# A change to a kernel

A Trainium2 kernel in Tile. Each change is traced through the code before it is run; then its result is given, and at the end why.

## The reference

~~~python
import jax, jax.numpy as jnp
from jax import lax
import numpy as np
D_MODEL = 1024
BATCH = 1
SEQ = 2048
DEPTH = 1
GRID_W = 64
N_HEADS = 8
N_KV_HEADS = 2
HEAD_DIM = 64
GQA_GROUP = N_HEADS // N_KV_HEADS
ATTN_WIDTH = N_HEADS * HEAD_DIM
KV_WIDTH = N_KV_HEADS * HEAD_DIM
LRU_WIDTH = D_MODEL - ATTN_WIDTH
LRU_BLOCKS = 8
LRU_BLOCK = LRU_WIDTH // LRU_BLOCKS
LRU_C = 8.0
LRU_CONV_W = 4
D_FF = 3 * D_MODEL
FFN_CONV_W = 3
Q_BLOCK = 128
ROPE_THETA = 10000.0
EPS = 1e-6
IN_WIDTH = ATTN_WIDTH + 2 * KV_WIDTH + 2 * LRU_WIDTH
kernel_name = "hymba_attn_rglru_convffn_encoder"
def rms_norm(x, g):
    xf = x.astype(jnp.float32)
    y = xf * lax.rsqrt(jnp.mean(xf * xf, axis=-1, keepdims=True) + EPS)
    return (y * g.astype(jnp.float32)).astype(x.dtype)
def depthwise_conv(x, w, b, left, right):
    y = lax.conv_general_dilated(
        x, w[:, None, :].astype(x.dtype), window_strides=(1,), padding=[(left, right)],
        dimension_numbers=("NWC", "WIO", "NWC"), feature_group_count=x.shape[-1])
    return y + b.astype(x.dtype)
def rope_1d(x, pos):
    d = x.shape[-1]
    inv_freq = 1.0 / (ROPE_THETA ** (jnp.arange(0, d, 2, dtype=jnp.float32) / d))
    ang = pos.astype(jnp.float32)[:, None] * inv_freq[None, :]
    cos = jnp.cos(ang)[None, :, None, :]
    sin = jnp.sin(ang)[None, :, None, :]
    xf = x.astype(jnp.float32)
    x1, x2 = xf[..., : d // 2], xf[..., d // 2:]
    return jnp.concatenate([x1 * cos - x2 * sin, x2 * cos + x1 * sin], axis=-1).astype(x.dtype)
def axial_rope(x, row, col):
    half = x.shape[-1] // 2
    return jnp.concatenate([rope_1d(x[..., :half], row), rope_1d(x[..., half:], col)], axis=-1)
def block_attention(q, k, v):
    B, S = q.shape[0], q.shape[1]
    nb = S // Q_BLOCK
    qg = q.reshape(B, nb, Q_BLOCK, N_KV_HEADS, GQA_GROUP, HEAD_DIM).transpose(1, 0, 2, 3, 4, 5)
    def one_block(qb):
        s = jnp.einsum("bqkgd,bskd->bkgqs", qb, k).astype(jnp.float32)
        p = jax.nn.softmax(s, axis=-1).astype(v.dtype)
        return jnp.einsum("bkgqs,bskd->bqkgd", p, v)
    o = lax.map(one_block, qg)
    return o.transpose(1, 0, 2, 3, 4, 5).reshape(B, S, ATTN_WIDTH)
def _linear_combine(left, right):
    a1, b1 = left
    a2, b2 = right
    return a1 * a2, a2 * b1 + b2
def rg_lru(xc, wa, ba, wx, bx, lam, reverse):
    B, S, _ = xc.shape
    xf = xc.astype(jnp.float32)
    xb = xf.reshape(B, S, LRU_BLOCKS, LRU_BLOCK)
    r = jax.nn.sigmoid(jnp.einsum("bshi,hij->bshj", xb, wa.astype(jnp.float32)) + ba.astype(jnp.float32))
    i = jax.nn.sigmoid(jnp.einsum("bshi,hij->bshj", xb, wx.astype(jnp.float32)) + bx.astype(jnp.float32))
    r = r.reshape(B, S, LRU_WIDTH)
    i = i.reshape(B, S, LRU_WIDTH)
    log_a = LRU_C * r * jax.nn.log_sigmoid(lam.astype(jnp.float32))
    a = jnp.exp(log_a)
    mult = jnp.sqrt(-jnp.expm1(2.0 * log_a))
    start = S - 1 if reverse else 0
    mult = jnp.where((jnp.arange(S) == start)[None, :, None], 1.0, mult)
    b = mult * i * xf
    _, h = lax.associative_scan(_linear_combine, (a, b), reverse=reverse, axis=1)
    return h
def setup_inputs(seed: int = 0) -> dict:
    key = jax.random.key(seed)
    ks = jax.random.split(key, 32)
    f32 = jnp.float32
    def nrm(k, shape, scale):
        return jax.random.normal(k, shape, f32) * scale
    def gain(k, shape):
        return 1.0 + 0.02 * jax.random.normal(k, shape, f32)
    def lam_init(k):
        u = jax.random.uniform(k, (DEPTH, LRU_WIDTH), f32, 0.9, 0.999)
        a = u ** (1.0 / LRU_C)
        return jnp.log(a) - jnp.log1p(-a)
    L = DEPTH
    return {
        "x": jax.random.normal(ks[0], (BATCH, SEQ, D_MODEL), f32),
        "norm1_g": gain(ks[1], (L, D_MODEL)),
        "w_in": nrm(ks[2], (L, D_MODEL, IN_WIDTH), D_MODEL ** -0.5),
        "q_norm_g": gain(ks[3], (L, HEAD_DIM)),
        "k_norm_g": gain(ks[4], (L, HEAD_DIM)),
        "lru_conv_w": nrm(ks[5], (L, LRU_CONV_W, LRU_WIDTH), LRU_CONV_W ** -0.5),
        "lru_conv_b": nrm(ks[6], (L, LRU_WIDTH), 0.01),
        "wa_f": nrm(ks[7], (L, LRU_BLOCKS, LRU_BLOCK, LRU_BLOCK), LRU_BLOCK ** -0.5),
        "ba_f": nrm(ks[8], (L, LRU_BLOCKS, LRU_BLOCK), 0.01),
        "wx_f": nrm(ks[9], (L, LRU_BLOCKS, LRU_BLOCK, LRU_BLOCK), LRU_BLOCK ** -0.5),
        "bx_f": nrm(ks[10], (L, LRU_BLOCKS, LRU_BLOCK), 0.01),
        "lam_f": lam_init(ks[11]),
        "wa_b": nrm(ks[12], (L, LRU_BLOCKS, LRU_BLOCK, LRU_BLOCK), LRU_BLOCK ** -0.5),
        "ba_b": nrm(ks[13], (L, LRU_BLOCKS, LRU_BLOCK), 0.01),
        "wx_b": nrm(ks[14], (L, LRU_BLOCKS, LRU_BLOCK, LRU_BLOCK), LRU_BLOCK ** -0.5),
        "bx_b": nrm(ks[15], (L, LRU_BLOCKS, LRU_BLOCK), 0.01),
        "lam_b": lam_init(ks[16]),
        "w_out": nrm(ks[17], (L, D_MODEL, D_MODEL), D_MODEL ** -0.5),
        "norm2_g": gain(ks[18], (L, D_MODEL)),
        "w_up": nrm(ks[19], (L, D_MODEL, 2 * D_FF), D_MODEL ** -0.5),
        "up_conv_w": nrm(ks[20], (L, FFN_CONV_W, 2 * D_FF), FFN_CONV_W ** -0.5),
        "up_conv_b": nrm(ks[21], (L, 2 * D_FF), 0.01),
        "w_down": nrm(ks[22], (L, D_FF, D_MODEL), D_FF ** -0.5),
        "final_g": gain(ks[23], (D_MODEL,)),
    }
def reference(x, norm1_g, w_in, q_norm_g, k_norm_g, lru_conv_w, lru_conv_b,
              wa_f, ba_f, wx_f, bx_f, lam_f, wa_b, ba_b, wx_b, bx_b, lam_b,
              w_out, norm2_g, w_up, up_conv_w, up_conv_b, w_down, final_g):
    B, S, _ = x.shape
    rows = S // GRID_W
    row = jnp.repeat(jnp.arange(rows, dtype=jnp.int32), GRID_W)
    col = jnp.tile(jnp.arange(GRID_W, dtype=jnp.int32), rows)
    splits = [ATTN_WIDTH, ATTN_WIDTH + KV_WIDTH, ATTN_WIDTH + 2 * KV_WIDTH,
              ATTN_WIDTH + 2 * KV_WIDTH + LRU_WIDTH]
    for l in range(DEPTH):
        h = rms_norm(x, norm1_g[l])
        z = h @ w_in[l]
        q, k, v, xr, yr = jnp.split(z, splits, axis=-1)
        q = rms_norm(q.reshape(B, S, N_HEADS, HEAD_DIM), q_norm_g[l])
        k = rms_norm(k.reshape(B, S, N_KV_HEADS, HEAD_DIM), k_norm_g[l])
        q = axial_rope(q, row, col) * (HEAD_DIM ** -0.5)
        k = axial_rope(k, row, col)
        v = v.reshape(B, S, N_KV_HEADS, HEAD_DIM)
        attn_out = block_attention(q, k, v)
        xc = depthwise_conv(xr, lru_conv_w[l], lru_conv_b[l], 2, 1)
        h_fwd = rg_lru(xc, wa_f[l], ba_f[l], wx_f[l], bx_f[l], lam_f[l], False)
        h_bwd = rg_lru(xc, wa_b[l], ba_b[l], wx_b[l], bx_b[l], lam_b[l], True)
        lru_out = ((h_fwd + h_bwd) * jax.nn.gelu(yr.astype(jnp.float32))).astype(x.dtype)
        mixed = jnp.concatenate([attn_out, lru_out], axis=-1) @ w_out[l]
        x = x + mixed
        h = rms_norm(x, norm2_g[l])
        u = depthwise_conv(h @ w_up[l], up_conv_w[l], up_conv_b[l], 1, 1)
        gate, val = jnp.split(u, 2, axis=-1)
        x = x + (jax.nn.gelu(gate) * val) @ w_down[l]
    return rms_norm(x, final_g)
_drawn_inputs = setup_inputs
def setup_inputs(seed=0):
    import zlib
    import numpy as np
    out = dict(_drawn_inputs(seed))
    spreads = {}
    factors = {'norm1_g': 4.126,
     'q_norm_g': 8.0,
     'k_norm_g': 8.0,
     'ba_f': 43.027,
     'bx_f': 40.27,
     'ba_b': 47.772,
     'bx_b': 43.629,
     'norm2_g': 11.763,
     'up_conv_b': 22.38,
     'final_g': 8.447}
    for name, (base, spread) in spreads.items():
        noise = np.random.default_rng([zlib.crc32(name.encode()), seed]).standard_normal(out[name].shape)
        drawn = base * np.exp(spread * noise) if base else spread * noise
        out[name] = __import__('jax').numpy.asarray(drawn.astype(out[name].dtype))
    for name, factor in factors.items():
        out[name] = (out[name] * factor).astype(out[name].dtype)
    return out
~~~

## The kernel

This version passes the check below. Parts that the changes do not touch are left out, as marked.

~~~python
import math
from contextlib import ExitStack
import numpy as np
import concourse.bass as bass
import concourse.tile as tile
from concourse import mybir
from concourse._compat import with_exitstack
F32 = mybir.dt.float32
F32R = mybir.dt.float32r
BF16 = mybir.dt.bfloat16
I32 = mybir.dt.int32
AF = mybir.ActivationFunctionType
# ... lines 13 to 18 left out
KT = 8
NB = 4
# ... lines 21 to 23 left out
CT = 4
# ... lines 25 to 27 left out
NU = NB * H
# ... lines 29 to 32 left out
def advance(g, n):
    for _ in range(n):
        next(g, None)
def tail_part(g, n):
    for _ in range(n):
        next(g, None)
# ... lines 39 to 42 left out
def run_all(*streams):
    live = [[g, 0, n] for g, n in streams if g is not None]
    while live:
        live.sort(key=lambda s: (s[1] + 1) / s[2])
        s = live[0]
        try:
            next(s[0])
# ... lines 50 to 52 left out
def weave(main, n, *sides):
    done = [0] * len(sides)
    for i in range(n):
        next(main, None)
        for j, (g, c, a, z) in enumerate(sides):
            due = min(c, max(0, -(-c * (i + 1 - a) // (z - a))))
            advance(g, due - done[j])
            done[j] = max(due, done[j])
    for _ in main:
        pass
@with_exitstack
def block_kernel(ctx, tc, x, g1, wqkv, wxy, qkg, rope, cw, cb, wg, bg, lam, w_out, g2,
                 w_up, ucw, ucb, w_down, gf, ident, out):
    nc = tc.nc
    ACT, DVE, POOL, PE, SP = nc.scalar, nc.vector, nc.gpsimd, nc.tensor, nc.sync
# ... lines 68 to 75 left out
    qhi_d = [dram.tile([H * HD, 512], F32R, name=f"qhi_d{c}") for c in range(NB)]
    qlo_d = [dram.tile([H * HD, 512], F32R, name=f"qlo_d{c}") for c in range(NB)]
    khi_d = [dram.tile([128, 512], F32R, name=f"khi_d{c}") for c in range(NB)]
    klo_d = [dram.tile([128, 512], F32R, name=f"klo_d{c}") for c in range(NB)]
    v_d = [dram.tile([128, 4, KV, 128], F32R, name=f"v_d{c}") for c in range(NB)]
    lru_d = [dram.tile([128, 4, S], F32, name=f"lru_d{ct}") for ct in range(CT)]
    o_d = [dram.tile([4, 128, 512], F32, name=f"o_d{c}") for c in range(NB)]
    sig_d = dram.tile([NB * 4, 2, 512], F32, name="sig_d")
    rin_d = dram.tile([NB * 4, 2, 512], F32, name="rin_d")
    last_d = dram.tile([2, 192, 512], F32, name="last_d")
    mx_d = [dram.tile([1, 512], F32R, name=f"mx_d{i}") for i in range(2)]
    x1_d = [dram.tile([4, 128, D], F32, name=f"x1_d{c}") for c in range(NB)]
# ... lines 88 to 112 left out
                PE.transpose(tp[:, r * 128:(r + 1) * 128], src[r][:, k * 128:(k + 1) * 128], idn)
            hi, lo, done = dst(k)
            if e_hi is ACT:
                ACT.activation(out=hi, in_=tp, func=AF.Copy, scale=g[:, k:k + 1])
            else:
                DVE.tensor_scalar(hi, tp, g[:, k:k + 1], None, ALU.mult)
            DVE.scalar_tensor_tensor(out=lo, in0=tp, scalar=g[:, k:k + 1], in1=f32(hi), op0=ALU.mult, op1=ALU.subtract)
            if done:
                done()
            yield
    with tc.manual_schedule():
        idn = load_const("idn", [128, 128], ident)
        g1_s = load_const("g1_s", [128, KT], g1)
        g2_s = load_const("g2_s", [128, KT], g2)
        rstd1 = const.tile([128, 16], F32, name="rstd1")
        edge = const.tile([128, 2 * KT], F32R, name="edge")
        def opener(stack, side="left"):
            def pool(name, bufs, **kw):
                return stack.enter_context(tc.tile_pool(name=name, bufs=bufs, side=side, **kw))
            return pool
        ph1 = ExitStack()
        pool = opener(ph1)
        hp = pool("hp", 9)
        xp = pool("xp", 4)
        ps_t = pool("ps_t", 2, space=PSUM)
        ps_m = pool("ps_m", 4, space=PSUM)
        phr = ExitStack()
        pool = opener(phr, "right")
        ps_g = pool("ps_g", 2, space=PSUM)
        lw = pool("l_w", 1)
        xrp = pool("l_xr", 6)
        t1 = pool("l_t1", 1)
        t2p = pool("l_t2", 2)
        rawp = pool("b_raw", 2)
        phy = ExitStack()
        wyp = opener(phy, "right")("b_wy", 1)
        xt, hT = {}, {}
        def load_x(b):
            xt[b] = []
            for r in range(4):
                t = xp.tile([128, D], F32, tag="x", name="x_t")
                dma(out=t, in_=x[(b * 4 + r) * 128:(b * 4 + r + 1) * 128, :])
                xt[b].append(t)
        def prep(b, first, eng):
            for r0 in (0, 2):
                if first:
                    ss = t2p.tile([128, 2], F32, tag="ss", name="ss")
                    for r in (r0, r0 + 1):
                        junk = t2p.tile([128, D], BF16, tag="gy", name="junk")
                        ACT.activation(out=junk, in_=xt[b][r], func=AF.Square, accum_out=ss[:, r - r0:r - r0 + 1])
                        yield
                    y = rsqrt(t2p, ss, 2, 1.0 / D, "r2")
                    DVE.tensor_copy(rstd1[:, b * 4 + r0:b * 4 + r0 + 2], y)
                for r in (r0, r0 + 1):
                    y = rstd1[:, b * 4 + r:b * 4 + r + 1]
                    if eng is ACT:
                        ACT.activation(out=xt[b][r], in_=xt[b][r], func=AF.Copy, scale=y)
                    else:
                        eng.tensor_scalar(xt[b][r], xt[b][r], y, 1.0, ALU.mult, ALU.mult)
                    yield
        def trans(b, after, e_hi):
            hT[b] = []
            def dst(k):
                p = hpx[-1] if b % 2 == 0 and k < 3 else hp
                hi = p.tile([128, 512], F32R, tag="hi", name="h_hi")
                lo = p.tile([128, 512], F32R, tag="lo", name="h_lo")
                hT[b].append((hi, lo))
                return hi, lo, None
            yield from transposed_split(ps_t, xt.pop(b), g1_s, dst, e_hi)
            if after is not None:
                load_x(after)
        def products(n, mm, done, tg=None, ahead=2):
            if tg is None:
                for i in range(n):
                    for k in range(KT):
                        mm(i, k)
                        if k % 2 and k < KT - 1:
                            yield
                    done(i)
                    yield
# ... lines 193 to 199 stand in the diff
                        if i == n - 1:
                            next(tg, None)
                        yield
            for _ in tg:
                pass
            for i in range(n):
                mm(i, KT - 2)
                mm(i, KT - 1)
                done(i)
                yield
        wg_s = lw.tile([128, 4, CT, 128], F32, name="wg_s")
        bg_s = lw.tile([128, 4, CT], F32, name="bg_s")
        cw_s = lw.tile([128, CT, 4], F32, name="cw_s")
        cb_s = lw.tile([128, CT], F32, name="cb_s")
        lam_s = lw.tile([128, 2 * CT], F32, name="lam_s")
        w8 = lw.tile([128, 2 * CT], F32, name="w8")
        w8n = lw.tile([128, 2 * CT], F32, name="w8n")
        st = lw.tile([128, CT], F32, name="st")
        def decay():
            a1 = t1.tile([128, 2 * CT], F32, name="la")
            y = t1.tile([128, 2 * CT], F32, name="ly")
            z = t1.tile([128, 2 * CT], F32, name="lz")
            q = t1.tile([128, 2 * CT], F32, name="lq")
            DVE.tensor_scalar(a1, lam_s, -1.0, None, ALU.mult)
            DVE.tensor_tensor(out=a1, in0=a1, in1=lam_s, op=ALU.min)
            ACT.activation(out=y, in_=a1, func=AF.Exp)
            DVE.tensor_scalar(z, y, 2.0, None, ALU.add)
            DVE.reciprocal(out=z, in_=z)
            DVE.tensor_tensor(out=z, in0=z, in1=y, op=ALU.mult)
            DVE.tensor_tensor(out=q, in0=z, in1=z, op=ALU.mult)
            DVE.tensor_scalar(y, q, 1.0 / 17, 1.0 / 15, ALU.mult, ALU.add)
            for c in (13, 11, 9, 7, 5, 3, 1):
                DVE.tensor_tensor(out=y, in0=y, in1=q, op=ALU.mult)
                DVE.tensor_scalar(y, y, 1.0 / c, None, ALU.add)
            DVE.tensor_tensor(out=y, in0=y, in1=z, op=ALU.mult)
            DVE.tensor_scalar(a1, lam_s, -1.0, 0.0, ALU.mult, ALU.max)
            DVE.scalar_tensor_tensor(out=y, in0=y, scalar=2.0, in1=a1, op0=ALU.mult, op1=ALU.add)
            DVE.tensor_scalar(w8, y, 8.0, None, ALU.mult)
            DVE.tensor_scalar(w8n, y, -8.0, None, ALU.mult)
        xr = {}
        def lru(s, e, b):
            n = e - s
            o = s - 512 * b + 4
            for c0 in range(0, CT, 2):
                rt, it, us, xcs = {}, {}, {}, {}
                both = [(ct, dr) for ct in (c0, c0 + 1) for dr in range(2)]
                def conv(ct):
                    xc = xcs[ct] = t1.tile([128, 512], F32, tag=f"xc{ct % 2}", name="xc")
                    src = lambda j: xr[b, ct][:, o + j - 2:o + j - 2 + n]
                    POOL.tensor_scalar(xc[:, 0:n], src(0), cw_s[:, ct, 0:1], cb_s[:, ct:ct + 1], ALU.mult, ALU.add)
                    for j in range(1, 4):
                        DVE.scalar_tensor_tensor(out=xc[:, 0:n], in0=src(j), scalar=cw_s[:, ct, j:j + 1],
                                                 in1=xc[:, 0:n], op0=ALU.mult, op1=ALU.add)
                def gate(ct, g):
                    ps = ps_g.tile([128, 512], F32, tag="pg", name="pg")
                    PE.matmul(ps[:, 0:n], lhsT=wg_s[:, g, ct, :], rhs=xcs[ct][:, 0:n], start=True, stop=True)
                    d = t1.tile([128, 512], F32, tag=f"g{g}{ct % 2}", name="gate")
                    ACT.activation(out=d[:, 0:n], in_=ps[:, 0:n], func=AF.Sigmoid, bias=bg_s[:, g, ct:ct + 1])
                    return d
                def decays(ct, dr):
                    r = rt[ct, dr] = gate(ct, 2 * dr)
                    w = dr * CT + ct
                    u = us[ct, dr] = t1.tile([128, 512], F32, tag=f"u{dr}{ct % 2}", name="u")
                    ACT.activation(out=u[:, 0:n], in_=r[:, 0:n], func=AF.Tanh, scale=w8[:, w:w + 1])
                def inputs(ct, dr):
                    d = it[ct, dr] = gate(ct, 2 * dr + 1)
                    POOL.tensor_tensor(out=d[:, 0:n], in0=d[:, 0:n], in1=xcs[ct][:, 0:n], op=ALU.mult)
                def powers(ct, dr):
                    r, u, w = rt[ct, dr], us[ct, dr], dr * CT + ct
                    ACT.activation(out=r[:, 0:n], in_=r[:, 0:n], func=AF.Exp, scale=w8n[:, w:w + 1])
                    sq = t2p.tile([128, 512], F32, tag="sq", name="sq")
                    DVE.tensor_tensor(out=sq[:, 0:n], in0=r[:, 0:n], in1=r[:, 0:n], op=ALU.mult)
                    DVE.scalar_tensor_tensor(out=u[:, 0:n], in0=sq[:, 0:n], scalar=1.0, in1=u[:, 0:n],
                                             op0=ALU.add, op1=ALU.mult)
                def store(ct, dr):
                    u, i = us[ct, dr], it[ct, dr]
                    if dr == 0 and s == 0:
                        DVE.memset(u[:, 0:1], 1.0)
                    if dr == 1 and e == S:
                        DVE.memset(u[:, n - 1:n], 1.0)
                    DVE.tensor_tensor(out=i[:, 0:n], in0=i[:, 0:n], in1=u[:, 0:n], op=ALU.mult)
                    if dr == 0:
                        hf = t2p.tile([128, 512], F32, tag="hf", name="hf")
                        DVE.tensor_tensor_scan(out=hf[:, 0:n], data0=rt[ct, 0][:, 0:n], data1=i[:, 0:n],
                                               initial=0.0 if s == 0 else st[:, ct:ct + 1],
                                               op0=ALU.mult, op1=ALU.add)
                        if e < S:
                            DVE.tensor_copy(st[:, ct:ct + 1], hf[:, n - 1:n])
                        dma(out=lru_d[ct][:, 2, s:e], in_=hf[:, 0:n])
                    else:
                        dma(out=lru_d[ct][:, 0, s:e], in_=rt[ct, 1][:, 0:n])
                        dma(out=lru_d[ct][:, 1, s:e], in_=i[:, 0:n])
# ... lines 292 to 297 stand in the diff
                    inputs(*q)
                    yield
                for q in (0, 2):
# ... lines 301 to 307 stand in the diff
                for q in (0, 2):
                    store(*both[q])
                    store(*both[q + 1])
                    yield
        pieces = {0: [(0, 510)], 1: [(510, 1022)], 2: [(1022, 1534)], 3: [(1534, 1790), (1790, 2048)]}
        def lru_of(b):
            for s, e in pieces[b]:
                yield from lru(s, e, b)
        phx = ExitStack()
        pool = opener(phx)
        wxp = pool("b_wx", 1)
        hpx = [pool("b_hx", 3)]
        gyp = pool("b_gy", 4)
        wx = {}
        def load_w(ct, e_hi=POOL, e_lo=POOL):
            raw = rawp.tile([128, KT, 128], F32, tag="raw", name="raw")
            dma(out=raw, in_=wxy[ct])
            wp = wxp if ct < CT else wyp
            hi = wp.tile([128, KT, 128], F32R, name=f"wx_hi{ct}")
            lo = wp.tile([128, KT, 128], F32R, name=f"wx_lo{ct}")
            split(hi, lo, raw, e_hi, e_lo)
            wx[ct] = hi, lo
        def project(b, ct0):
            ps = {}
            def mm(i, k):
                if i not in ps:
                    ps[i] = ps_m.tile([128, 512], F32, tag="pm", name="pm")
                w_hi, w_lo = wx[ct0 + i]
                hi, lo = hT[b][k]
                for n, (lh, rh) in enumerate(((w_hi, hi), (w_hi, lo), (w_lo, hi))):
                    PE.matmul(ps[i], lhsT=lh[:, k, :], rhs=rh, start=k == 0 and n == 0, stop=k == KT - 1 and n == 2)
            return ps, mm
        def emit_xr(b, tg, ahead=2):
            ps, mm = project(b, 0)
            def done(ct):
                t = xrp.tile([128, 517], F32, tag="xr", name="xr")
                xr[b, ct] = t
                if b == 0:
                    POOL.memset(t[:, 0:4], 0.0)
                else:
                    POOL.tensor_scalar(t[:, 0:4], xr[b - 1, ct][:, 512:516], 1.0, 1.0, ALU.mult, ALU.mult)
                if b == NB - 1:
                    POOL.memset(t[:, 516:517], 0.0)
                ACT.activation(out=t[:, 4:516], in_=ps[ct], func=AF.Copy)
            yield from products(CT, mm, done, tg, ahead)
        def emit_yr(b):
            ps, mm = project(b, CT)
            gy = {}
            def gelu(ct, src):
                ACT.activation(out=gy[ct], in_=src, func=AF.Gelu_apprx_tanh)
                dma(out=lru_d[ct][:, 3, b * 512:(b + 1) * 512], in_=gy[ct])
            def done(ct):
                if b < NB - 1:
                    gy[ct] = gyp.tile([128, 512], F32, tag="gy", name="gy")
                    DVE.tensor_copy(gy[ct], ps[ct])
                    if ct == CT - 1:
                        for c in range(CT):
                            gelu(c, gy[c])
                elif ct % 2:
                    for c in (ct - 1, ct):
                        gy[c] = t2p.tile([128, 512], F32, tag="gy", name="gy")
                        gelu(c, ps[c])
            yield from products(CT, mm, done)
        load_x(0)
        load_w(0, POOL, POOL)
        load_w(1, POOL, POOL)
        for t, src in ((cw_s, cw), (cb_s, cb), (lam_s, lam), (bg_s, bg)):
            dma(out=t, in_=src)
        run_all((prep(0, True, DVE), 8))
        load_w(2, ACT, DVE)
        load_w(3, ACT, DVE)
        dma(out=wg_s, in_=wg)
        for ct in range(CT, 2 * CT):
            load_w(ct)
        decay()
        run_all((emit_xr(0, trans(0, 1, ACT)), 16))
        for b in range(NB - 1):
# ... lines 385 to 391 stand in the diff
        wq_lo = wqp.tile([128, KT, 512], F32R, name="wq_lo")
        def load_wq():
            for k in range(0, KT, 2):
                raw = rawp.tile([128, 2, 512], F32, tag="raw", name="raw")
                dma(out=raw, in_=wqkv[:, k:k + 2, 0:512])
                split(wq_hi[:, k:k + 2, :], wq_lo[:, k:k + 2, :], raw, ACT, DVE)
                yield
        tail = lru_of(NB - 1)
        weave(emit_yr(NB - 1), 16, (tail, 32, 0, 16), (prep(2, False, POOL), 4, 4, 16), (load_wq(), 4, 1, 9))
        phy.close()
        phk = ExitStack()
        with ExitStack() as ph:
            pool = opener(ph)
            wp = pool("a_w", 1)
            s1 = pool("a_s1", 1)
            sp_ = pool("a_s", 2)
            zps = [pool("a_z", 4)]
            phz = ExitStack()
            phh = ExitStack()
            qkg_s = wp.tile([128, 2, HD], F32, name="qkg_s")
            dma(out=qkg_s, in_=qkg)
            DVE.tensor_scalar(qkg_s[:, 0, :], qkg_s[:, 0, :], HD ** -0.5, None, ALU.mult)
            wk_hi = wp.tile([128, KT, 256], F32R, name="wk_hi")
            wk_lo = wp.tile([128, KT, 256], F32R, name="wk_lo")
            for k0 in range(0, KT, 4):
                raw = rawp.tile([128, 4, 256], F32, tag="raw", name="raw")
                dma(out=raw, in_=wqkv[:, k0:k0 + 4, 512:768])
                split(wk_hi[:, k0:k0 + 4, :], wk_lo[:, k0:k0 + 4, :], raw, ACT, DVE)
            def tables(b):
                cs = s1.tile([128, 2, 4, HD], F32, tag="cs", name="cs")
                dma(out=cs, in_=rope[:, :, b * 4:b * 4 + 4, :])
                tab = s1.tile([128, 2, 2, 4, HD], F32, tag="tab", name="tab")
                for i in range(2):
                    gcos = qkg_s[:, i:i + 1, :].to_broadcast([128, 4, HD])
                    POOL.tensor_tensor(out=tab[:, i, 0], in0=cs[:, 0], in1=gcos, op=ALU.mult)
                    for o in range(2):
                        gs = qkg_s[:, i:i + 1, 32 * (1 - o):32 * (1 - o) + 32].to_broadcast([128, 4, 32])
                        POOL.tensor_tensor(out=tab[:, i, 1, :, 32 * o:32 * o + 32],
                                           in0=cs[:, 1, :, 32 * o:32 * o + 32], in1=gs, op=ALU.mult)
                return tab
            def rope_rows(z, y, tab, i, nh):
                DVE.tensor_tensor(out=z, in0=z, in1=y.to_broadcast([128, nh, HD]), op=ALU.mult)
                t2 = sp_.tile([128, nh, HD], F32, tag="sq", name="t2")
                zs = z.rearrange("p h (o d) -> p h o d", o=2)[:, :, ::-1, :]
                sin = tab[1].rearrange("p (u o d) -> p u o d", u=1, o=2)
                cos = tab[0].rearrange("p (u d) -> p u d", u=1)
                POOL.tensor_tensor(out=t2.rearrange("p h (o d) -> p h o d", o=2), in0=zs,
                                   in1=sin.to_broadcast([128, nh, 2, 32]), op=ALU.mult)
                DVE.tensor_tensor(out=z, in0=z, in1=cos.to_broadcast([128, nh, HD]), op=ALU.mult)
                DVE.tensor_tensor(out=z, in0=z, in1=t2, op=ALU.add)
            zq_t, zk_t = {}, {}
            def kv_proj(b, tg=None):
                zk_t[b] = s1.tile([128, 4, 128], F32, tag="zk", name="zk_s")
                ssk = sp_.tile([128, 8], F32, tag="ssk", name="ssk")
                vhl = s1.tile([128, 4, KV, 128], F32R, tag="vhl", name="vhl")
                ps = {}
                def mm(r, k):
                    if r not in ps:
                        ps[r] = (ps_k or ps_m).tile([128, 512], F32, tag="pm", name="zk")[:, 0:256]
                    hi, lo = hT[b][k]
                    for n, (lh, rh) in enumerate(((hi, wk_hi), (hi, wk_lo), (lo, wk_hi))):
                        PE.matmul(ps[r], lhsT=lh[:, r * 128:(r + 1) * 128], rhs=rh[:, k, :],
                                  start=k == 0 and n == 0, stop=k == KT - 1 and n == 2)
                def done(r):
                    sq = sp_.tile([128, 512], F32, tag="sq", name="sq")
                    ACT.activation(out=sq[:, 0:128], in_=ps[r][:, 0:128], func=AF.Square)
                    ACT.activation(out=zk_t[b][:, r, :], in_=ps[r][:, 0:128], func=AF.Copy)
                    vps = ps[r][:, 128:256].rearrange("p (g d) -> p g d", d=HD)
                    ACT.activation(out=vhl[:, r, :, 64:128], in_=vps, func=AF.Copy)
                    DVE.tensor_reduce(out=ssk[:, r * 2:r * 2 + 2],
                                      in_=sq[:, 0:128].rearrange("p (h d) -> p h d", d=HD), axis=AX.X, op=ALU.add)
                    DVE.tensor_tensor(out=vhl[:, r, :, 0:64], in0=vps, in1=f32(vhl[:, r, :, 64:128]), op=ALU.subtract)
                    if r == 3:
                        dma(out=v_d[b], in_=vhl)
                        zk_t[b, "y"] = rsqrt(sp_, ssk, 8, 1.0 / HD, "r8")
                yield from products(4, mm, done, tg)
            def to_dram(zs, hi_d, lo_d):
                tp = ps_t.tile([128, 512], F32, tag="tp", name="tz")
                for r in range(4):
                    PE.transpose(tp[:, r * 128:(r + 1) * 128], zs[r], idn)
                th = sp_.tile([128, 512], F32R, tag="th", name="th")
                tl = sp_.tile([128, 512], F32R, tag="tl", name="tl")
                split(th, tl, tp, ACT, DVE)
                dma(out=hi_d, in_=th)
                dma(out=lo_d, in_=tl)
            def k_rope(b, tab):
                z = zk_t[b].rearrange("p r (h d) -> p (r h) d", d=HD)
                DVE.tensor_tensor(out=z, in0=z, in1=zk_t[b, "y"].rearrange("p (h o) -> p h o", o=1).to_broadcast([128, 8, HD]),
                                  op=ALU.mult)
                t2 = sp_.tile([128, 4, KV, HD], F32, tag="sq", name="t2")
                z4 = zk_t[b].rearrange("p r (h d) -> p r h d", d=HD)
                for o in range(2):
                    sin = tab[:, 1, 1, :, 32 * o:32 * o + 32].rearrange("p r (u d) -> p r u d", u=1)
                    DVE.tensor_tensor(out=t2[:, :, :, 32 * o:32 * o + 32], in0=z4[:, :, :, 32 * (1 - o):32 * (1 - o) + 32],
                                      in1=sin.to_broadcast([128, 4, KV, 32]), op=ALU.mult)
                cos = tab[:, 1, 0].rearrange("p r (u d) -> p r u d", u=1)
                DVE.tensor_tensor(out=z4, in0=z4, in1=cos.to_broadcast([128, 4, KV, HD]), op=ALU.mult)
                DVE.tensor_tensor(out=z4, in0=z4, in1=t2, op=ALU.add)
                yield
            def k_out(b):
                to_dram([zk_t[b][:, r, :] for r in range(4)], khi_d[b], klo_d[b])
                yield
            def q_proj(b, tg=None):
                ssq = sp_.tile([128, 32], F32, tag="ssq", name="ssq")
                zq_t[b] = []
                ps = {}
                def mm(r, k):
                    if r not in ps:
                        ps[r] = ps_m.tile([128, 512], F32, tag="pm", name="zq")
                    hi, lo = hT[b][k]
                    for n, (lh, rh) in enumerate(((hi, wq_hi), (hi, wq_lo), (lo, wq_hi))):
                        PE.matmul(ps[r], lhsT=lh[:, r * 128:(r + 1) * 128], rhs=rh[:, k, :],
                                  start=k == 0 and n == 0, stop=k == KT - 1 and n == 2)
                def done(r):
                    sq = sp_.tile([128, 512], F32, tag="sq", name="sq")
                    ACT.activation(out=sq, in_=ps[r], func=AF.Square)
                    z = zps[1 - b % 2].tile([128, 512], F32, tag="zq", name="zq_s")
                    ACT.activation(out=z, in_=ps[r], func=AF.Copy)
                    DVE.tensor_reduce(out=ssq[:, r * 8:r * 8 + 8], in_=sq.rearrange("p (h d) -> p h d", d=HD),
                                      axis=AX.X, op=ALU.add)
                    zq_t[b].append(z)
                    if r % 2:
                        zq_t[b, r // 2] = rsqrt(sp_, ssq[:, r * 8 - 8:r * 8 + 8], 16, 1.0 / HD, "r16")
                yield from products(4, mm, done, tg)
            def q_post(b, tab):
                for r in range(4):
                    y = zq_t[b, r // 2].rearrange("p (r h o) -> p r h o", r=2, o=1)
                    z = zq_t[b][r].rearrange("p (h d) -> p h d", d=HD)
                    rope_rows(z, y[:, r % 2], (tab[:, 0, 0, r, :], tab[:, 0, 1, r, :]), 0, 8)
                    yield
            def q_out(b):
                for p in range(4):
                    to_dram([zq_t[b][r][:, p * 128:(p + 1) * 128] for r in range(4)],
                            qhi_d[b][p * 128:(p + 1) * 128, :], qlo_d[b][p * 128:(p + 1) * 128, :])
                    yield
            def idle(n):
                for _ in range(n):
                    yield
            tabs = {}
            def load_kv(b):
                cols = slice(b * 512, (b + 1) * 512)
                for g in range(KV):
                    dma(out=ka[g][0:64, cols], in_=khi_d[b][g * 64:(g + 1) * 64, :])
                    dma(out=ka[g][64:128, cols], in_=klo_d[b][g * 64:(g + 1) * 64, :])
                    dma(out=kb[g][0:64, cols], in_=khi_d[b][g * 64:(g + 1) * 64, :])
                dma(out=vt[:, b * 4:(b + 1) * 4, :, 0:128], in_=v_d[b])
            ps_k = None
            weave(q_proj(3), 16, (tail, 33, 0, 16))
            weave(kv_proj(3), 16)
            tabs[3] = tables(3)
            phr.close()
            rpool = opener(phk, "right")
            kvp = rpool("c_kv", 1)
            pool = opener(phz, "right")
            zps.append(pool("a_z2", 4))
            ps_k = pool("a_pk", 2, space=PSUM)
            hpx.append(opener(phh)("a_hx", 3))
            ka = [kvp.tile([128, S], F32R, name=f"ka{g}") for g in range(KV)]
            kb = [kvp.tile([65, S], F32R, name=f"kb{g}") for g in range(KV)]
            vt = kvp.tile([128, 16, KV, 130], F32R, name="vt")
            for g in range(KV):
                POOL.memset(f32(kb[g][64:65, :]), 1.0)
            POOL.memset(f32(vt[:, :, :, 128:130]), 1.0)
            for b in (2, 1):
                post = chain(k_rope(b + 1, tabs[b + 1]), q_post(b + 1, tabs[b + 1]), k_out(b + 1), idle(3), q_out(b + 1))
                run_all((q_proj(b, trans(b, b - 1, ACT)), 16), (post, 14))
                load_kv(b + 1)
                tabs[b] = tables(b)
                run_all((kv_proj(b), 16), (prep(b - 1, False, ACT), 4))
            ps_k = None
            run_all((kv_proj(0, trans(0, None, ACT)), 16), (chain(k_rope(1, tabs[1]), q_post(1, tabs[1]), k_out(1)), 6))
            load_kv(1)
            tabs[0] = tables(0)
            run_all((q_proj(0), 16), (chain(q_out(1), k_rope(0, tabs[0]), k_out(0)), 6))
            load_kv(0)
            run_all((q_post(0, tabs[0]), 4))
            run_all((q_out(0), 4))
            phh.close()
            phz.close()
        phx.close()
        ph1.close()
        phw = ExitStack()
        pool = opener(phw)
        wop = pool("d_w", 1)
        lp = pool("d_l", 2)
        mlps = {1: pool("d_ml", 1)}
        mps = {1: pool("d_m", 1)}
        wo_hi = wop.tile([128, KT, D], F32R, name="wo_hi")
        wo_lo = wop.tile([128, KT, D], F32R, name="wo_lo")
        stb = wop.tile([128, CT], F32, name="stb")
        def split_wo():
            for k in range(KT):
                raw = lp.tile([128, D], F32, tag="l", name="raw")
                dma(out=raw, in_=w_out[:, k, :])
                yield
                ACT.activation(out=wo_hi[:, k, :], in_=raw, func=AF.Copy)
                yield
                for j in range(4):
                    cols = slice(j * 256, j * 256 + 256)
                    POOL.tensor_tensor(out=wo_lo[:, k, cols], in0=raw[:, cols], in1=f32(wo_hi[:, k, cols]),
                                       op=ALU.subtract)
                    yield
        mix = {}
        ops_ = [lp]
        def mix_parts(v):
            cols = slice(v * 256, (v + 1) * 256)
            def load(ct):
                t = lp.tile([128, 4, 256], F32, tag="l", name="l")
                dma(out=t, in_=lru_d[ct][:, :, cols])
                return t
            def parts(pool, src, t):
                hi = pool.tile([128, 256], F32R, tag=f"mh{t}", name="mh")
                lo = pool.tile([128, 256], F32R, tag=f"ml{t}", name="ml")
                split(hi, lo, src, ACT, DVE)
                return hi, lo
            ld = [load(0), load(1)]
            c, half = divmod(v, 2)
            early = ops_[-1] is not lp
            if early:
                o4 = ops_[-1].tile([128, 4, 256], F32, tag="l", name="o_t")
                dma(out=o4, in_=o_d[c][:, :, half * 256:half * 256 + 256].rearrange("k p q -> p k q"))
            yield
            def lru_part(ct):
                a, bq, hf, gy = (ld[ct][:, i, :] for i in range(4))
                hb = lp.tile([128, 256], F32, tag="hb", name="hb")
                DVE.tensor_tensor_scan(out=hb[:, ::-1], data0=a[:, ::-1], data1=bq[:, ::-1],
                                       initial=0.0 if v == 2 * NB - 1 else stb[:, ct:ct + 1],
                                       op0=ALU.mult, op1=ALU.add)
                DVE.tensor_copy(stb[:, ct:ct + 1], hb[:, 0:1])
                DVE.tensor_tensor(out=hf, in0=hf, in1=hb, op=ALU.add)
                DVE.tensor_tensor(out=hf, in0=hf, in1=gy, op=ALU.mult)
# ... lines 623 to 642 left out
        with ExitStack() as ph:
# ... lines 644 to 655 left out
            order = [(c, j) for c in range(NB - 1, -1, -1) for j in range(H)]
# ... lines 657 to 804 left out
            def attention():
# ... lines 806 to 814 left out
                for m in range(8 * NU):
# ... lines 816 to 827 left out
                    for g in ends:
                        next(g, None)
# ... lines 830 to 848 left out
            run_all((att, 18), (mix_parts(2 * NB - 1), 16))
# ... lines 850 to 864 left out
        NV = 2 * NB
# ... lines 866 to 952 left out
        next(nxt)
        for v in range(NV - 1, -1, -1):
# ... lines 955 to 965 left out
            if v < NV - 1:
                next(last, None)
# ... lines 968 to 974 left out
            if v < NV - 1:
                next(last, None)
# ... lines 977 to 983 left out
            if nxt:
                next(nxt)
# ... lines 986 to 992 left out
        with ExitStack() as ph:
# ... lines 994 to 1144 left out
            for i, (h, f) in enumerate(steps):
                load_w(i + 1)
                g = up(i, 0)
                for k in range(KT):
                    next(g, None)
                    if i == 0 and k > 2:
                        next(h2_, None)
                    if k < LAG and i > 1:
                        next(dn)
# ... lines 1154 to 1171 left out
                for k in range(KT):
                    next(g, None)
                    if LAG <= k < (KT if i + 1 < len(steps) else 5) and i:
                        next(dn)
# ... lines 1176 to 1261 left out
~~~

## The check

Each version is built for the chip and then run in the instruction-level simulator with its race detector on. The run must end, and the outputs must be finite and agree with the reference within bounds. A version can fail by a data race, a semaphore race, a deadlock, NaN or inf, wrong values, a read of memory that it has not written, or a refusal by the build. The simulator fills memory that was never written with NaN and refuses most reads of bytes that still belong to an earlier tile. Tile gives a tile its slot at its first write; tiles of one tag take their slots in the order in which the code first writes them, while other ready work may be reordered; a deadlock over slots is found when the kernel is built. The race detector takes semaphore waits and drains, with what follows from them, as order. Queue order serves between TensorE's matmuls and transposes, except in the row-tile case below; on another engine it does not order a compute instruction's write after an earlier compute instruction's read, whatever the distance. It also counts as data races, when nothing orders them, two engines on one PSUM bank and 32-partition quadrant, reads included; two matmuls from different row tiles of one tiling mode into one bank and quadrant; and two Pool instructions in which different Q7 cores both read or both write the same 16 partitions, the cores being counted from each operand's start partition. A wait on an engine's compute instruction covers its earlier compute instructions. Most reads of SBUF or PSUM bytes last written under another tensor's name are refused, padding included.

## Change 1, to the kernel above

~~~diff
--- before.py
+++ after.py
@@ -193,7 +193,14 @@
                 return
             if ahead == 2:
                 advance(tg, 2)
-            for k in range(KT - 2):
+            for i, k in ((0, 0), (1, 0), (2, 0), (0, 1), (1, 1), (2, 1), (3, 0), (3, 1)):
+                mm(i, k)
+                if i % 2:
+                    yield
+                if i + k == 3:
+                    next(tg, None)
+            next(tg, None)
+            for k in range(2, KT - 2):
                 for i in range(n):
                     mm(i, k)
                     if i % 2:
@@ -292,6 +299,8 @@
                 for ct in (c0, c0 + 1):
                     conv(ct)
                     yield
+                yield
+                yield
                 for q in both:
                     decays(*q)
                     yield
@@ -301,7 +310,6 @@
                     powers(*both[q])
                     powers(*both[q + 1])
                     yield
-                yield
                 for q in both:
                     ACT.activation(out=us[q][:, 0:n], in_=us[q][:, 0:n], func=AF.Sqrt)
                 yield
@@ -385,7 +393,7 @@
             side = lru_of(b)
             tg = trans(b + 1, (2, 3, 2)[b], ACT)
             weave(emit_yr(b), 16, (prep(b + 1, True, POOL), 9, 0, 8), (side, 16, 0, 16), (tg, 3, 9, 15))
-            weave(emit_xr(b + 1, tg, 3), 16, (side, 17, 0, 16))
+            weave(emit_xr(b + 1, tg, 3), 16, (side, 18, 0, 16))
         phx.close()
         wqp = opener(phx)("a_wq", 1)
         wq_hi = wqp.tile([128, KT, 512], F32R, name="wq_hi")
~~~

### Trace

1. Hunks in order.
 - `products`: the k = 0 and k = 1 passes become an explicit list of eight (i, k) pairs with three `next(tg, None)` calls. Touches `pm` banks, `tp`, `hi`/`lo`, and through `trans` the `x` tag.
 - `lru`, after the `conv` loop: two bare yields added.
 - `lru`, before the Sqrt loop: one bare yield removed.
 - Block loop: the side count in the `emit_xr` weave goes from 17 to 18.

2. `products`, operand availability. Is `hT[b][k]` always appended before `mm(i, k)`? With `ahead == 2`, two steps give k = 0 and 1, which serve all eight pairs. `next(tg)` fires where i + k is 3: after (2,1) and after (3,0). A third follows the list. So five steps are done before k = 2, and k = 2..5 add one each, while k = 5 needs six and has eight. With `ahead` 3, the weave's `(tg, 3, 9, 15)` has made three steps already, so the lead is larger. Every index exists.

3. `products`, accumulation. For each i, k = 0 comes before k = 1, so `start=k == 0 and n == 0` stays the first matmul of its bank. `pm` has four buffers of one 2 KiB bank each, so interleaving the groups crosses no zero region: the Trainium skill's PSUM page limits a `first_mm` clear to its own bank. First writes still go i = 0, 1, 2, 3. Yields come at (1,0), (1,1), (3,0), (3,1): four, as two passes gave before, so 16 in total remain.

4. Does the extra `next(tg)` create a slot cycle? The generator has eight yields; the ninth call finishes it and runs `load_x(after)`. By then all transposes of the popped `xt` tiles are written, so the four `x` slots have no later reader. For `hi`/`lo`, in `emit_xr(b + 1)` the reads of `hT[b]` by `emit_yr(b)` were all written in the preceding weave; in `q_proj(2)` and `q_proj(1)` the preceding `kv_proj` wrote them. No old tile has an accessor later than the new first write.

5. `lru` yields. Per pair of ct, before: conv 2, decays/inputs 8 (two for each of four q), powers 2, bare 1, Sqrt 1, store 2: 16. After: conv 2, bare 2, 8, powers 2, Sqrt 1, store 2: 17. A piece has two pairs (c0 = 0, 2), so 32 becomes 34.

6. Are blocks 0 to 2 driven to the end? Each has one piece. The `emit_yr` weave gives 16; the `emit_xr` weave at i = 15 has due = ceil(18*16/16) = 18. The sum is 34, and the 34th step runs the last `store` pair up to its yield, after which nothing is left. Hence the 18.

7. And block 3? `pieces[3]` is `[(1534, 1790), (1790, 2048)]`: two pieces, formerly 64 yields, now 68. The drivers are `(tail, 32, 0, 16)` beside `emit_yr` and `(tail, 33, 0, 16)` beside `q_proj(3)`: 65, untouched by the diff. It formerly covered 64 with one to spare; now three steps are missing.

8. What is missing? The last pair (c0 = 2, s = 1790) has yields 52 to 68. Step 65 is its 14th, the second `powers` yield. Steps 66, 67 and 68 (Sqrt, store for ct 2, store for ct 3) are never called. Next come `weave(kv_proj(3), 16)`, which has no tail, and `phr.close()`, which closes the pools `lru` works in. No printed line resumes `tail`; the left-out lines further down cannot be seen, though they run after those pools close.

9. Consequence. `lru_d[2]` and `lru_d[3]` get no write to planes 0, 1 and 2 over 1790:2048; plane 3 comes from `gelu`. `mix_parts(7)` reads `lru_d[ct][:, :, 1792:2048]` whole in `load(ct)`. The printed calls load 0 and 1; those for 2 and 3 are left out, but `lru_part(ct)` and a `stb` of width CT serve all four, and the reference concatenates all 512 LRU channels. Those planes were never written, so the DMA reads fill. The scan would take NaN as decay and input and pass it to `stb` and the output.

10. Forecast. The build should find nothing: both DRAM tiles have other writes, and a generator left suspended emits nothing. The reordering in `products` is sound. The fault is certain on every schedule: the drive count for `tail` was not raised to 68. It is met first when the mixing stage loads the unwritten `lru_d` bytes, before NaN reaches an output, so a read of unwritten memory ranks above E.

Verdict before the run: it reads memory that it has not written, or goes out of bounds (chance of passing: 4 in 100).

### Result

The version produced NaN or inf.

~~~text
NonfiniteError: lru_d2_82 has 98304 nan elements, 75%
~~~

## Why change 1 failed

Another version passed the same check. Against the failing version:

~~~diff
--- before.py
+++ after.py
@@ -405,7 +405,7 @@
                 split(wq_hi[:, k:k + 2, :], wq_lo[:, k:k + 2, :], raw, ACT, DVE)
                 yield
         tail = lru_of(NB - 1)
-        weave(emit_yr(NB - 1), 16, (tail, 32, 0, 16), (prep(2, False, POOL), 4, 4, 16), (load_wq(), 4, 1, 9))
+        weave(emit_yr(NB - 1), 16, (tail, 34, 0, 16), (prep(2, False, POOL), 4, 4, 16), (load_wq(), 4, 1, 9))
         phy.close()
         phk = ExitStack()
         with ExitStack() as ph:
@@ -544,7 +544,7 @@
                     dma(out=kb[g][0:64, cols], in_=khi_d[b][g * 64:(g + 1) * 64, :])
                 dma(out=vt[:, b * 4:(b + 1) * 4, :, 0:128], in_=v_d[b])
             ps_k = None
-            weave(q_proj(3), 16, (tail, 33, 0, 16))
+            weave(q_proj(3), 16, (tail, 35, 0, 16))
             weave(kv_proj(3), 16)
             tabs[3] = tables(3)
             phr.close()
~~~

The count of `tail` steps decides the case, and it comes from the code. The bare yields take each pair of `lru` from 16 to 17 yields: conv 2, bare 2, decays and inputs 8, powers 2, Sqrt 1, store 2. A piece goes from 32 to 34, and block 3 has two pieces, so 68. `(tail, 32, 0, 16)` and `(tail, 33, 0, 16)` give 65. The last pair gets 14 of its 17 steps. Its Sqrt and both `store` steps are never emitted, so `lru_d[2]` and `lru_d[3]` lack planes 0 to 2 over 1790:2048. In the passing kernel the need was 64, and 65 covered it.

The message fits the load of `lru_d[2][:, :, 1792:2048]`: 128·4·256 = 131072 elements, of which three planes are 98304, or 75%. Plane 3 comes from `gelu`. That load of ct 2 stands in left-out lines, so it is likely the reader, not shown.

Both repaired lines are needed: 34 + 35 = 69 covers 68, while raising either alone gives 67 and loses the last `store`. They cure the fault, since the stores are emitted.

A chip (not run) would be harmed: the code holds no such stores, so the mixing would take whatever HBM held.

The trace in hindsight. The cause was right, but the stated form was not. Steps 5 to 8 decided it: 17 yields per pair, 68 needed, 65 given, steps 66 to 68 missing; all recount correctly.

Step 10 is false in "a read of unwritten memory ranks above E": the check reported NaN elements in `lru_d2_82`, not an unwritten read. Step 9 had named the right bytes and that NaN fill, and 98304 of 131072 confirms its three planes.

Step 9 rested on left-out lines for the loads of ct 2 and 3, and step 8 for nothing later resuming `tail`; the message bears out both for `lru_d[2]` and says nothing of the load of ct 3. The passing version keeps the reordered list in `products`, so the verdict of steps 2 to 4 stands in the simulator.

To carry over. When a change adds or removes yields in a generator driven by fixed step counts, recount the yields for every caller, including the block with a different number of pieces, and compare the sum with each driver.
